# Deferring the SSD branch's Strassen-style operand sums behind a DRAM read-back, with all z columns moved into paired products and some loads and adds moved to the GpSimd queue

A Trainium2 kernel in Tile, reviewed for correctness before it was run.

## The reference

~~~python
import jax, jax.numpy as jnp
from jax import lax
import numpy as np
D_MODEL = 1024
BATCH = 1
SEQ = 1024
DEPTH = 1
CHUNK = 64
EPS = 1e-6
SSD_EXPAND = 2
SSD_INNER = SSD_EXPAND * D_MODEL
SSD_HEAD_DIM = 64
SSD_HEADS = SSD_INNER // SSD_HEAD_DIM
SSD_GROUPS = 4
SSD_HPG = SSD_HEADS // SSD_GROUPS
SSD_STATE = 128
SSD_CONV = 4
SSD_XBC = SSD_INNER + 2 * SSD_GROUPS * SSD_STATE
SCONV_DIM = D_MODEL
SCONV_K = 3
FFN_HIDDEN = ((8 * D_MODEL + 767) // 768) * 256
IN_SIZES = (SSD_INNER, SSD_XBC, SSD_HEADS, SCONV_DIM, SCONV_DIM, SCONV_DIM, D_MODEL, D_MODEL)
IN_DIM = sum(IN_SIZES)
IN_SPLITS = tuple(int(v) for v in np.cumsum(IN_SIZES)[:-1])
kernel_name = 'hybrid_ssd_shortconv_gated_block'
def rmsnorm(x, w):
    x32 = x.astype(jnp.float32)
    y = x32 * lax.rsqrt(jnp.mean(x32 * x32, axis=-1, keepdims=True) + EPS)
    return (y * w.astype(jnp.float32)).astype(x.dtype)
def causal_depthwise_conv(x, w):
    k = w.shape[0]
    return lax.conv_general_dilated(
        x, w[:, None, :].astype(x.dtype), window_strides=(1,), padding=[(k - 1, 0)],
        dimension_numbers=('NWC', 'WIO', 'NWC'), feature_group_count=x.shape[-1])
def ssd_chunked_scan(x, dt, a, bm, cm):
    bsz, seqlen = x.shape[0], x.shape[1]
    nc = seqlen // CHUNK
    def to_chunks(t):
        return jnp.moveaxis(t.reshape((bsz, nc, CHUNK) + t.shape[2:]), 1, 0)
    causal = jnp.tril(jnp.ones((CHUNK, CHUNK), dtype=bool))[None, :, :, None, None]
    def step(state, inp):
        xc, dtc, bc, cc = inp
        acum = jnp.cumsum(dtc * a, axis=1)
        seg = acum[:, :, None] - acum[:, None, :]
        decay = jnp.exp(jnp.where(causal, seg, -jnp.inf))
        cb = jnp.einsum('blgn,bsgn->blsg', cc, bc)
        xdt = xc * dtc[..., None]
        scores = cb[..., None] * decay
        y_diag = jnp.einsum('blsgr,bsgrp->blgrp', scores, xdt)
        y_off = jnp.einsum('blgn,bgrpn->blgrp', cc, state) * jnp.exp(acum)[..., None]
        to_end = jnp.exp(acum[:, -1:] - acum)
        new_state = (state * jnp.exp(acum[:, -1])[..., None, None]
                     + jnp.einsum('bsgn,bsgr,bsgrp->bgrpn', bc, to_end, xdt))
        return new_state, y_diag + y_off
    state0 = jnp.zeros((bsz, SSD_GROUPS, SSD_HPG, SSD_HEAD_DIM, SSD_STATE), jnp.float32)
    _, ys = lax.scan(step, state0, (to_chunks(x), to_chunks(dt), to_chunks(bm), to_chunks(cm)))
    return jnp.moveaxis(ys, 0, 1).reshape(x.shape)
def hybrid_mixer(h, w_in, ssd_conv_w, ssd_conv_b, dt_bias, a_log, d_skip, ssd_norm_w,
                 w_ssd_proj, sconv_w, w_sconv_proj, w_o):
    bsz, seqlen, _ = h.shape
    u = h @ w_in
    z, xbc, dt_raw, s_b, s_c, s_x, g_a, g_b = jnp.split(u, IN_SPLITS, axis=-1)
    xbc = jax.nn.silu(causal_depthwise_conv(xbc, ssd_conv_w) + ssd_conv_b)
    xs, bm, cm = jnp.split(xbc, (SSD_INNER, SSD_INNER + SSD_GROUPS * SSD_STATE), axis=-1)
    xs32 = xs.astype(jnp.float32).reshape(bsz, seqlen, SSD_GROUPS, SSD_HPG, SSD_HEAD_DIM)
    dt = jax.nn.softplus(dt_raw.astype(jnp.float32) + dt_bias.astype(jnp.float32))
    dt = dt.reshape(bsz, seqlen, SSD_GROUPS, SSD_HPG)
    a = -jnp.exp(a_log.astype(jnp.float32)).reshape(SSD_GROUPS, SSD_HPG)
    bm32 = bm.astype(jnp.float32).reshape(bsz, seqlen, SSD_GROUPS, SSD_STATE)
    cm32 = cm.astype(jnp.float32).reshape(bsz, seqlen, SSD_GROUPS, SSD_STATE)
    y = ssd_chunked_scan(xs32, dt, a, bm32, cm32)
    y = y + d_skip.astype(jnp.float32).reshape(SSD_GROUPS, SSD_HPG)[..., None] * xs32
    y = y.reshape(bsz, seqlen, SSD_INNER) * jax.nn.silu(z.astype(jnp.float32))
    yg = y.reshape(bsz, seqlen, SSD_GROUPS, SSD_INNER // SSD_GROUPS)
    yg = yg * lax.rsqrt(jnp.mean(yg * yg, axis=-1, keepdims=True) + EPS)
    y = (yg.reshape(bsz, seqlen, SSD_INNER) * ssd_norm_w.astype(jnp.float32)).astype(h.dtype)
    branch_a = y @ w_ssd_proj
    v = causal_depthwise_conv(s_c * s_x, sconv_w)
    branch_b = (s_b * v) @ w_sconv_proj
    merged = jax.nn.sigmoid(g_a) * branch_a + jax.nn.sigmoid(g_b) * branch_b
    return merged @ w_o
def swiglu(h, w_gate, w_up, w_down):
    return (jax.nn.silu(h @ w_gate) * (h @ w_up)) @ w_down
def setup_inputs(seed: int = 0) -> dict:
    key = jax.random.key(seed)
    ks = jax.random.split(key, 20)
    f32 = jnp.float32
    def nrm(k, shape, scale):
        return jax.random.normal(k, shape, f32) * scale
    x = jax.random.normal(ks[0], (BATCH, SEQ, D_MODEL), f32)
    dt_init = jnp.exp(jax.random.uniform(ks[5], (DEPTH, SSD_HEADS), f32, np.log(1e-3), np.log(1e-1)))
    dt_bias = dt_init + jnp.log(-jnp.expm1(-dt_init))
    return {
        'x': x,
        'norm_mix_w': 1.0 + nrm(ks[1], (DEPTH, D_MODEL), 0.05),
        'w_in': nrm(ks[2], (DEPTH, D_MODEL, IN_DIM), D_MODEL ** -0.5),
        'ssd_conv_w': nrm(ks[3], (DEPTH, SSD_CONV, SSD_XBC), SSD_CONV ** -0.5),
        'ssd_conv_b': nrm(ks[4], (DEPTH, SSD_XBC), 0.01),
        'dt_bias': dt_bias,
        'a_log': jnp.log(jax.random.uniform(ks[6], (DEPTH, SSD_HEADS), f32, 1.0, 16.0)),
        'd_skip': 1.0 + nrm(ks[7], (DEPTH, SSD_HEADS), 0.1),
        'ssd_norm_w': 1.0 + nrm(ks[8], (DEPTH, SSD_INNER), 0.05),
        'w_ssd_proj': nrm(ks[9], (DEPTH, SSD_INNER, D_MODEL), SSD_INNER ** -0.5),
        'sconv_w': nrm(ks[10], (DEPTH, SCONV_K, SCONV_DIM), SCONV_K ** -0.5),
        'w_sconv_proj': nrm(ks[11], (DEPTH, SCONV_DIM, D_MODEL), SCONV_DIM ** -0.5),
        'w_o': nrm(ks[12], (DEPTH, D_MODEL, D_MODEL), D_MODEL ** -0.5),
        'norm_ffn_w': 1.0 + nrm(ks[13], (DEPTH, D_MODEL), 0.05),
        'w_gate': nrm(ks[14], (DEPTH, D_MODEL, FFN_HIDDEN), D_MODEL ** -0.5),
        'w_up': nrm(ks[15], (DEPTH, D_MODEL, FFN_HIDDEN), D_MODEL ** -0.5),
        'w_down': nrm(ks[16], (DEPTH, FFN_HIDDEN, D_MODEL), FFN_HIDDEN ** -0.5),
        'final_norm_w': 1.0 + nrm(ks[17], (D_MODEL,), 0.05),
    }
def reference(x, norm_mix_w, w_in, ssd_conv_w, ssd_conv_b, dt_bias, a_log, d_skip, ssd_norm_w,
              w_ssd_proj, sconv_w, w_sconv_proj, w_o, norm_ffn_w, w_gate, w_up, w_down,
              final_norm_w):
    h = x
    for i in range(DEPTH):
        h = h + hybrid_mixer(rmsnorm(h, norm_mix_w[i]), w_in[i], ssd_conv_w[i], ssd_conv_b[i],
                             dt_bias[i], a_log[i], d_skip[i], ssd_norm_w[i], w_ssd_proj[i],
                             sconv_w[i], w_sconv_proj[i], w_o[i])
        h = h + swiglu(rmsnorm(h, norm_ffn_w[i]), w_gate[i], w_up[i], w_down[i])
    return rmsnorm(h, final_norm_w)
_drawn_inputs = setup_inputs
def setup_inputs(seed=0):
    import zlib
    import numpy as np
    out = dict(_drawn_inputs(seed))
    spreads = {}
    factors = {'ssd_conv_b': 8.0}
    for name, (base, spread) in spreads.items():
        noise = np.random.default_rng([zlib.crc32(name.encode()), seed]).standard_normal(out[name].shape)
        drawn = base * np.exp(spread * noise) if base else spread * noise
        out[name] = __import__('jax').numpy.asarray(drawn.astype(out[name].dtype))
    for name, factor in factors.items():
        out[name] = (out[name] * factor).astype(out[name].dtype)
    return out
~~~

## The kernel before

This version passed the check below.

Parts that the change does not touch are left out, as marked.

~~~python
from contextlib import ExitStack
import concourse.bass as bass
import concourse.tile as tile
from concourse import mybir
from concourse._compat import with_exitstack
from concourse.masks import make_identity, make_upper_triangular
F32 = mybir.dt.float32
F32R = mybir.dt.float32r
AF = mybir.ActivationFunctionType
ALU = mybir.AluOpType
P = 128
S = 1024
D = 1024
KT = D // P
NT = S // P
G = 4
HPG = 8
H = G * HPG
NS = 128
INNER = 2048
XBC0 = INNER
B0 = XBC0 + INNER
# ... lines 23 to 29 left out
FH = 2816
FT = FH // P
EPS = 1e-6
NPAGES = 47
@with_exitstack
def hybrid_block(ctx: ExitStack, tc: tile.TileContext, x, nmw, w_in, cw, cb, dtb, alog, dsk, snw,
                 wssd, scw, wsc, wo, nfw, wg, wu, wd, fnw, out):
    nc = tc.nc
    ET = mybir.EngineType
# ... lines 39 to 41 left out
    cp = ctx.enter_context(tc.tile_pool(name="cp", bufs=1))
    pp = ctx.enter_context(tc.tile_pool(name="pp", bufs=NPAGES))
    sp = ctx.enter_context(tc.tile_pool(name="sp", bufs=2))
    sm = ctx.enter_context(tc.tile_pool(name="sm", bufs=8, space=bass.MemoryType.PSUM))
    dr = ctx.enter_context(tc.tile_pool(name="dr", bufs=1, space=bass.MemoryType.DRAM))
# ... lines 47 to 50 left out
    def page(s, shape=(P, 1024), dt=F32):
        return pp.tile(list(shape), dt, tag="pg", name=nm(s))
    def bank(s):
        return sm.tile([P, 512], F32, tag="sm", name=nm(s))
    HB = (P, 2, 512)
    def split(src, s, shape, neg=False):
# ... lines 57 to 64 left out
        return hi, lo
    def mm3(o, lh, ll, rh, rl, first, last):
        nc.tensor.matmul(o, lh, rh, start=first, stop=False)
        nc.tensor.matmul(o, lh, rl, start=False, stop=False)
        nc.tensor.matmul(o, ll, rh, start=False, stop=last)
    ident = cp.tile([P, P], F32, name="ident")
    make_identity(nc, ident)
    caus = cp.tile([P, P], F32, name="caus")
    make_upper_triangular(nc, caus, val=1.0, diag=True)
    ones = cp.tile([P, 1], F32, name="ones")
    nc.vector.memset(ones, 1.0)
    epst = cp.tile([P, 1], F32, name="epst")
    nc.vector.memset(epst, EPS)
    def rstd_of(ssq, n, s):
        shp = list(ssq.shape)
        v = sp.tile(shp, F32, tag="rv", name=nm(s + "v"))
        nc.vector.tensor_scalar(v, ssq, 1.0 / n, EPS, op0=ALU.mult, op1=ALU.add)
        r = sp.tile(shp, F32, tag="rr", name=nm(s + "r"))
        nc.scalar.activation(r, v, AF.Sqrt)
        nc.vector.reciprocal(r, r)
        q = sp.tile(shp, F32, tag="rq", name=nm(s + "q"))
# ... lines 86 to 99 left out
    def rows_acc(src, s):
        return src, [], sp.tile([P, len(src)], F32, tag="ssq", name=nm(s + "ss"))
# ... lines 102 to 130 left out
    class Slab:
        def __init__(self, src, shape, s="w"):
            self.src, self.shape, self.s = src, shape, s
            self.st = self.hl = None
        def load(self, eng=None):
            if self.st is None:
                self.st = page(self.s + "s", self.shape)
                (eng or nc.sync).dma_start(self.st, self.src)
        def split(self):
# ... lines 140 to 143 left out
            return self.hl
    def wslab(w, c0, cols=P, r0=0):
        return Slab(w[r0:r0 + D, c0:c0 + cols].rearrange("(k p) f -> p k f", p=P), (P, KT, cols))
    def wrows(w, r0, n, c0, cols):
# ... lines 148 to 168 left out
    LD, LS = 3, 1
    def run(jobs):
        slabs = [j[0] for j in jobs]
        for i, (slab, pe, ev) in enumerate(jobs):
# ... lines 173 to 180 left out
            del wh, wl
    def every(gen):
        for _ in gen:
            pass
    xt = [page("x") for _ in range(NT)]
    wdt_s = sp.tile([P, KT * H], F32, tag="eb", bufs=3, name="wdts").rearrange("p (k h) -> p k h", h=H)
    warm = cp.tile([P, 1], F32, name="warm")
# ... lines 188 to 201 left out
    d2 = cp.tile([16, 2], F32, name="d2")
    dtbc = cp.tile([H, 1], F32, name="dtbc")
    al = cp.tile([P, 1], F32, name="al")
# ... lines 205 to 209 left out
    rd = sp.tile([P, 512], F32, tag="st", name="rd")[:16, 0:P].rearrange("a (b c) -> a b c", c=64)
    cols = cp.tile([P, 192], F32, name="cols")
# ... lines 212 to 218 left out
    ac_d = dr.tile([NT, H, P], F32, name="ac_d")
    e_d = dr.tile([NT, H, P], F32, name="e_d")
    xbc_g = [dr.tile([6 * P, S], F32, name=f"xbc_g{i}") for i in range(G)]
    z_g = [dr.tile([512, S], F32, name=f"z_g{i}") for i in range(G)]
    z_d = [z_g[i // 4][i % 4 * P:i % 4 * P + P, :] for i in range(16)]
    b12_d = dr.tile([2, P, 2, 512], F32, name="b12_d")
    y_g = [dr.tile([512, S], F32, name=f"y_g{i}") for i in range(G)]
    v_g = [dr.tile([512, S], F32, name=f"v_g{i}") for i in range(2)]
# ... lines 227 to 229 left out
    ga_a, gb_a = dr.tile([D, S], F32, name="ga_a"), dr.tile([D, S], F32, name="gb_a")
    ga_d = [ga_a[i * P:i * P + P, :] for i in range(KT)]
    gb_d = [gb_a[i * P:i * P + P, :] for i in range(KT)]
    rs_d = [dr.tile([4, P], F32, name=f"rs_d{i}") for i in range(2 * G)]
    dtt = cp.tile([P, NT, H], F32, name="dtt")
    wdt = cp.tile([P, NT, H], F32, name="wdt")
    pac = cp.tile([P, NT, H], F32, name="pac")
    V = nc.vector
    def time_steps(ps):
        a = cp.tile([P, 1], F32, name="a")
# ... lines 240 to 317 left out
    def prep_eb(j):
        g, c = items[j]
        if c > 0:
            eb = bufs["e", j] = sp.tile([P, 4, P], F32, tag="eb", bufs=3, name=nm("eb"))
# ... lines 322 to 324 left out
    def prep2(j):
        g, c = items[j]
        ab = bufs[j]
        if 0 < c < NT - 1:
            bufs["c", j] = cd = sp.tile([P, HPG], F32, tag=f"cd{j % 2}", name=nm("cd"))
# ... lines 330 to 339 left out
    def part1(j):
# ... lines 341 to 365 left out
        if not last:
            bh = sp.tile([P, P], F32R, tag="bh", name=nm("bh"))
# ... lines 368 to 373 left out
        cbm = sp.tile([P, P], F32, tag="cbm", name=nm("cbm"))
        V.tensor_mul(cbm, pcb[:, 0:P], caus)
        if not last:
            bl = sp.tile([P, P], F32R, tag="bl", name=nm("bl"))
# ... lines 378 to 389 left out
    def part2(j):
# ... lines 391 to 397 left out
        if not last:
            ns = sp.tile([P, HPG * 64], F32, tag="st", name=nm("st"))
# ... lines 400 to 407 left out
        if not last:
# ... lines 409 to 411 left out
            if c == 0:
                nc.scalar.activation(ns, pst, AF.Copy)
            else:
                V.tensor_add(ns, ns, pst)
# ... lines 416 to 427 left out
        if c % 4 == 3:
            norms.append(norm(g, c // 4, *cur.pop(j // 4)["y"]))
        if j + 2 < len(items):
            prep_eb(j + 2)
    def norm(g, hf, y0, y1):
        ys, o = (y0, y1), slice(hf * 512, hf * 512 + 512)
        for i in range(2):
            z = page("z", HB)
            nc.sync.dma_start(z, z_g[g][256 * i:256 * i + 256, o].rearrange("(r p) l -> p r l", p=P))
            if i == 0:
                zs = z
        yield
        yield
        for y, z in zip(ys, (zs, z)):
            V.tensor_mul(y, y, z)
        yield
        yield
        sa, sb = page("sa", HB), page("sa", HB)
        nc.scalar.activation(sa, y0, AF.Square)
        nc.scalar.activation(sb, y1, AF.Square)
# ... lines 448 to 459 left out
        prt = bank("prt")
        nc.tensor.transpose(prt[:4, :P], rs, ident)
        rst = sp.tile([4, P], F32, tag="rst", name=nm("rst"))
        nc.scalar.activation(rst, prt[:4, :P], AF.Copy)
        rd_ = rs_d[2 * g + hf]
        nc.gpsimd.dma_start(rd_, rst)
        rbc = page("rbc", (P, 512))
        nc.gpsimd.dma_start(rbc, rd_.rearrange("c l -> (c l)").partition_broadcast(P))
        for _ in range(4):
            yield
        for r in range(4):
            z = ys[r // 2][:, r % 2]
            V.scalar_tensor_tensor(z, z, snc(4 * g + r), rbc, op0=ALU.mult, op1=ALU.mult)
            if r % 2:
                yield
                if hf == 0 or r > 1:
                    nc.gpsimd.dma_start(y_g[g][128 * (r - 1):128 * (r + 1), o].rearrange("(r p) l -> p r l", p=P),
                                      ys[r // 2])
        if hf == 0:
            kept[g] = ys
            return
        b11, b21 = kept.pop(g)
        b12, b22 = ys
        t1, t2 = page("s1", HB), page("s2", HB)
        for t, a, b, f in ((t1, b11, b12, "T1"), (t2, t1, b22, "T2"), (b12, b12, b22, "T3"), (b21, b21, t2, "T4")):
            V.tensor_add(t, a, b)
            nc.gpsimd.dma_start(yt_d[f][256 * g:256 * g + 256, :].rearrange("(k p) f -> p k f", p=P), t)
            yield
    def scans():
        def step_norms():
            for n in norms[::-1]:
                if next(n, 0) == 0:
                    norms.remove(n)
        def one(f, j):
            f(j)
            step_norms()
        want(0, 0)
        want(0, 2)
        prep(0)
        prep(1)
        prep_eb(1)
        yield
        prep2(0)
        for j in range(len(items)):
            one(part1, j)
            yield
            if j > 0:
# ... lines 507 to 513 left out
    def conv_silu(i):
        def f(u):
# ... lines 516 to 518 left out
            for sh in (1, 2, 3):
                V.scalar_tensor_tensor(acc[:, sh:], u[:, :S - sh], cwc(3 - sh, i), acc[:, sh:],
                                       op0=ALU.mult, op1=ALU.add)
                if sh < 3:
                    yield
            del u
            nc.scalar.activation(acc, acc, AF.Silu)
            nc.scalar.dma_start(xbc_d[i], acc)
            yield
        return f
    def silu_z(i):
        def f(u):
            nc.scalar.activation(u, u, AF.Silu)
            nc.scalar.dma_start(z_d[i], u)
            yield
        return f
# ... lines 535 to 541 left out
    def conv_sx(j):
        def f(u):
# ... lines 544 to 546 left out
            v = held[j] = page("v")
            nc.scalar.activation(v, sc, AF.Copy, scale=scc(2, j))
            yield
            for sh in (1, 2):
                V.scalar_tensor_tensor(v[:, sh:], sc[:, :S - sh], scc(2 - sh, j), v[:, sh:],
                                       op0=ALU.mult, op1=ALU.add)
                yield
        return f
    def conv_sb(j):
        def f(u):
            v = held.pop(j)
            V.tensor_mul(v, u, v)
            nc.sync.dma_start(v_d[j], v)
# ... lines 560 to 563 left out
    def gate_raw(dst):
        hold = []
        def f(ps, hf):
            if hf == 0:
                hold.append(page("gt"))
# ... lines 569 to 572 left out
    NEG_A, NEG_B = (1, 3, 4, 5, 7), (1, 2, 4, 6, 7)
    A_OF = {1: "A11", 2: "A12", 3: "S4", 4: "A22", 5: "S1", 6: "S2", 7: "S3"}
    B_OF = {1: "B11", 2: "B21", 3: "B22", 4: "T4", 5: "T1", 6: "T2", 7: "T3"}
    ORDER = (1, 2, 6, 5, 7, 3, 4)
    def mmc(o, lh, ll, rh, rl, first, last):
        nc.tensor.matmul(o, lh, rh, start=first, stop=False, skip_group_check=True)
        nc.tensor.matmul(o, lh, rl, start=False, stop=False, skip_group_check=True)
# ... lines 580 to 602 left out
    def weight_forms(s, kind, kh):
        return {f"{kind}{i}": dr.tile([kh * P, 576], F32, name=f"{s}_d{i}")[:, 0:512] for i in range(1, 5)}
    FU = FT // 2
# ... lines 606 to 625 left out
    class Chunk:
        def __init__(self, g, n, k, w):
            self.g, self.n, self.k, self.w = g, n, k, w
            self.last = k + w == g.kh
            self.raw = self.ops = None
        def load(self):
            self.raw = []
            for f, of, s in ((self.g.fa, A_OF, "ca"), (self.g.fb, B_OF, "cb")):
# ... lines 634 to 662 left out
    class Gemm:
        def __init__(self, kh, fa, fb, order, neg, ev, first=None):
            self.kh, self.fa, self.fb, self.order, self.neg, self.ev, self.first = kh, fa, fb, order, neg, ev, first
            self.chain = {}
# ... lines 667 to 690 left out
    T = {}
# ... lines 692 to 696 left out
    def half_b(name, k):
        h, l = T[name][k // 2]
        return h[:, k % 2, :], l[:, k % 2, :]
    class Pair:
        def __init__(self, c0, done):
            self.done = done
            self.y, self.x = wslab(w_in, c0), wslab(w_in, c0 + P)
            self.ops, self.hl = {}, {}
        def sums(self, what):
# ... lines 706 to 718 left out
        def hi(self, what):
# ... lines 720 to 724 left out
            self.hl[what] = t
            nc.scalar.activation(t[0], self.source(what), AF.Copy)
        def lo(self, what):
            h, l = self.hl.pop(what)
            V.tensor_sub(l, self.source(what), h.bitcast(F32))
            if what in ("A1", "S4"):
# ... lines 731 to 734 left out
        def pe(self, n):
            ah, al = self.ops.pop(n)
            if n == 1:
                self.b = bank("pb")
# ... lines 739 to 741 left out
            for k in range(4):
                bh, bl = half_b(B_OF[n], k)
                mmc(o, ah[:, k], al[:, k], bh, bl, k == 0 and n in (1, 2, 5), k == 3 and n in (2, 3, 4))
        def ev(self, n):
            lo, hi = slice(0, 512), slice(512, 1024)
            if n == 1:
                self.u1 = page("u")
                nc.scalar.activation(self.u1[:, lo], self.b, AF.Copy)
            elif n == 2:
                V.tensor_add(self.u1[:, lo], self.u1[:, lo], self.d)
            elif n == 6:
                nc.scalar.activation(self.u1[:, hi], self.b, AF.Copy)
            elif n == 5:
                self.u2 = page("u")
                nc.scalar.activation(self.u2[:, hi], self.d, AF.Copy)
            elif n == 7:
                V.tensor_add(self.u2[:, hi], self.u2[:, hi], self.b)
            elif n == 3:
                V.tensor_add(self.u1[:, hi], self.u1[:, hi], self.d)
                side.append(self.done[0](self.u1))
                self.u1 = self.d = None
            else:
                nc.scalar.activation(self.u2[:, lo], self.b, AF.Copy)
                side.append(self.done[1](self.u2))
                self.u2 = self.b = None
    z_pairs = [Pair(i * P, (silu_z(i), silu_z(i + 1))) for i in range(0, 12, 2)]
    x_pairs = [Pair(XBC0 + i * P, (conv_silu(i), conv_silu(i + 1))) for g in range(G)
               for i in (4 * g, 4 * g + 2)]
    bc_pairs = [Pair(XBC0 + i * P, (conv_silu(i), conv_silu(i + 1))) for i in (16, 18, 20, 22)]
    sc_pairs = [Pair(c0 + j * P, (f(j), f(j + 1))) for j in (0, 2, 4, 6)
                for c0, f in ((SC0, conv_sc), (SX0, conv_sx), (SB0, conv_sb))]
    first = z_pairs[:3]
    rest_p = []
    conv_p = [bc_pairs[0], bc_pairs[2], x_pairs[0], x_pairs[1], x_pairs[2], x_pairs[3], bc_pairs[1], bc_pairs[3]] + \
        x_pairs[4:]
    free_p = sc_pairs + z_pairs[3:]
    while conv_p or free_p:
        if conv_p:
            rest_p.append(conv_p.pop(0))
        if free_p:
            rest_p.append(free_p.pop(0))
    pairs = first + rest_p
    NF = len(first)
    slots = [(p, n) for n in (1, 2, 5, 6, 7, 3, 4) for p in first] + \
        [(p, n) for p in rest_p for n in ORDER]
    STAGES = {1: ((2, "A1", 3), (0, "A1", 2)), 2: (), 6: ((1, "S3", 3), (1, "S2", 3), (2, "S2", 3), (0, "S2", 2)),
              5: ((1, "S1", 3), (2, "S1", 3), (0, "S1", 2)), 7: ((1, "S4", 3), (2, "S4", 3), (0, "S4", 2)), 3: (),
              4: ((2, "A2", 4), (0, "A2", 3))}
    when = {}
    for i, (p, n) in enumerate(slots):
        for stage, what, d in STAGES[n]:
            if p not in first or what not in ("S3", "A1"):
                when.setdefault(i - d, []).append((stage, i, p, what))
        if p in first and n == 5:
            when.setdefault(i - 4, []).append((1, i, p, "S3"))
    def make(i):
        for stage, _, p, what in sorted(when.pop(i, []), key=lambda e: e[:2]):
            (p.lo, p.sums, p.hi)[stage](what)
    loaded = [0]
    def load_pairs(n):
        while loaded[0] < min(n, len(pairs)):
            pairs[loaded[0]].y.load()
            pairs[loaded[0]].x.load()
            loaded[0] += 1
    def slot(i):
        p, n = slots[i]
        p.pe(n)
        p.ev(n)
    z_held = []
    def z_raw(i):
        def f(ps, hf):
            if hf == 0:
                z_held.append((i, page("gt")))
            nc.scalar.activation(z_held[-1][1][:, hf * 512:hf * 512 + 512], ps, AF.Copy)
            if hf and len(z_held) == 2:
                for k, t in z_held:
                    nc.scalar.activation(t, t, AF.Silu)
                    nc.scalar.dma_start(z_d[k], t)
                z_held.clear()
        return f
    direct = [(wslab(w_in, i * P), z_raw(i)) for i in range(12, 16)]
    for j in range(KT):
        direct += [(wslab(w_in, GA0 + j * P), gate_raw(ga_d[j])), (wslab(w_in, GB0 + j * P), gate_raw(gb_d[j]))]
    scan_steps = scans()
    turn, SCAN_STEPS = [0, 0], 2 * G * NT + 1
    def pump_scan(n=1):
        for _ in range(n):
            next(scan_steps, None)
    def direct_hi(slab):
        slab.load()
        slab.hl = page("wh", slab.shape, F32R), page("wl", slab.shape, F32R)
        nc.scalar.activation(slab.hl[0], slab.st, AF.Copy)
    def direct_lo(slab):
        V.tensor_sub(slab.hl[1], slab.st, slab.hl[0].bitcast(F32))
        slab.st = None
    def direct_tile(i):
        slab, ev = direct[i]
        wh, wl = slab.hl
        slab.hl = None
        for hf in range(2):
            ps = bank("pr")
            for k in range(KT):
                bh, bl = half_b(f"B{k // 4 + 1}{hf + 1}", k % 4)
                mm3(ps, wh[:, k, :], wl[:, k, :], bh, bl, k == 0, k == KT - 1)
                turn[0] += 1
                due = turn[0] * SCAN_STEPS // (len(direct) * 2 * KT - 4)
                if due > turn[1]:
                    turn[1] = due
                    pump_scan()
                if k % 8 == 5:
                    pump_aux()
                if i + 1 < len(direct) and (hf, k) == (0, 1):
                    direct_hi(direct[i + 1][0])
                if i + 1 < len(direct) and (hf, k) == (0, 7):
                    direct_lo(direct[i + 1][0])
                if i + 2 < len(direct) and (hf, k) == (0, 2):
                    direct[i + 2][0].load()
            ev(ps, hf)
    TO = {1: (0, 0), 2: (0, 0), 6: (0, 1), 5: (1, 1), 7: (1, 1), 3: (0, 1), 4: (1, 0)}
    class Merge:
        def __init__(self, gd, plus):
            self.gd, self.plus = gd, plus
            self.c, self.g = {}, {}
        def first(self, c):
            n = c.n
            if n not in (2, 7, 3, 4):
                return
            i, j = TO[n]
            if c.k == 0:
                self.g[i, j] = [page("gt", HB) for _ in range(2)]
                for m in range(2):
                    cols_of(self.gd[512 * i + 256 * m:512 * i + 256 * m + 256, :], j, 2)(self.g[i, j][m])
# ... lines 874 to 876 left out
        def ev(self, n, m, o):
            i, j = TO[n]
            if n in (1, 6, 5) and m == 0:
                self.c[i, j] = [page("mc", HB) for _ in range(2)]
            if n == 4:
                t = self.g[i, j][m // 2]
                V.scalar_tensor_tensor(t[:, m % 2, :], t[:, m % 2, :], -1.0, o, op0=ALU.mult, op1=ALU.mult)
                self.c[i, j] = self.g[i, j]
            else:
                t = self.c[i, j][m // 2][:, m % 2, :]
                if n in (1, 6, 5):
                    nc.scalar.activation(t, o, AF.Copy, scale=1.0 if i == j else -1.0)
                else:
                    (V.tensor_add if i == j else V.tensor_sub)(t, t, o)
            if m == 3 and n in (2, 7, 3, 4):
                side.append(self.gated(n, i, j))
        def gated(self, n, i, j):
            if n == 4:
# ... lines 895 to 925 left out
    my = Merge(ga_a, mv.c)
    def a_raw(w, at):
        return lambda f, k, n: blk(w, at(int(f[2]) - 1, k), n, int(f[1]) - 1)
    def fa_v(f, k, n):
# ... lines 930 to 938 left out
    def fb_y(f, k, n):
        if f[0] == "T":
            return wfrm(yt_d, f, k, n)
        return cols_of(y_g[k // 2][256 * (int(f[1]) - 1):256 * int(f[1]), :], int(f[2]) - 1, n)
    A_IN_C = {"A11": (0, 0), "A12": (1, 0), "A22": (1, 1)}
    def fa_o(f, k, n, now=False):
        return my.c[A_IN_C.get(f, f)][k // 2] if now else None
    def fb_o(f, k, n):
        return wfrm(wo_d, f, k, n) if f[0] == "T" else blk(wo, 4 * (int(f[1]) - 1) + k, n, int(f[2]) - 1)
    h1 = [None] * NT
    hn = [None] * NT
    sq1 = cp.tile([P, NT, 2], F32, name="sq1")
# ... lines 951 to 964 left out
    def h1_rows(half, act):
        ts = range(4 * half, 4 * half + 4)
        s = sp.tile([P, 4], F32, tag="ssq", name=nm("hss"))
# ... lines 968 to 972 left out
        return rows
    gv = Gemm(4, fa_v, fb_v, ORDER, NEG_A, mv.ev, mv.first)
    gy = Gemm(8, fa_y, fb_y, ORDER, NEG_A, my.ev, my.first)
    go = Gemm(4, fa_o, fb_o, (1, 5, 6, 3, 2, 7, 4), NEG_B, ev_o, first_o)
    ms = Stream(gv, gy, go)
    h1_d = [dr.tile([P, D], F32, name=f"h1_d{i}") for i in range(NT)]
    u_d = [dr.tile([P, FU, 512], F32, name=f"u_d{i}") for i in range(7)]
    U_AT = {"A11": 0, "A12": 1, "A22": 2, "S1": 3, "S2": 4, "S3": 5, "S4": 6}
    def ffn_phase():
        T = {}
        nfn = cp.tile([P, KT], F32, name="nfn")
        V.tensor_scalar_mul(nfn, nfc, -1.0)
        def put(name, pages):
            T[name] = []
            for pg in pages:
                T[name].append(split(pg, "t", HB))
                yield
        def wcol(half, k):
            return (nfn if half == k // 4 else nfc)[:, k:k + 1]
        raw0, raw1 = ([], []), ([], [])
        def first_half():
            rows0 = h1_rows(0, (3,))
            yield
            yield
            yield from fill(rows0, raw0, 0, wcol)
            yield from put("B11", raw0[0])
            yield from put("B21", raw0[1])
        def second_half(rows):
            yield from fill(rows, raw1, 1, wcol)
            t1 = [page("t1", HB) for _ in range(2)]
            for k in range(2):
                V.tensor_add(t1[k], raw1[0][k], raw0[0][k])
            t2 = [page("t2", HB) for _ in range(2)]
            for k in range(2):
                V.scalar_tensor_tensor(t2[k], raw1[1][k], -1.0, t1[k], op0=ALU.mult, op1=ALU.subtract)
            raw0[0].clear()
            every(put("T2", t2))
            yield
            every(put("T1", t1))
            yield
            for k in range(2):
                V.tensor_add(raw1[0][k], raw1[1][k], raw1[0][k])
            every(put("T3", raw1[0]))
            yield
            every(put("B22", raw1[1]))
            yield
            for k in range(2):
                V.tensor_sub(raw0[1][k], raw0[1][k], t2[k])
            every(put("T4", raw0[1]))
            yield
        later = []
        def unit(u):
            raw, opd, cur = {}, {}, {}
            MADE = {"A11": ("A11", None), "A12": ("A12", None), "A22": ("A22", None), "S1": ("A21", "A22"),
                    "S2": ("A11", "S1"), "S3": ("A11", "A21"), "S4": ("A12", "S2")}
            def block(f, t, j, w):
                i, l = int(f[1]), int(f[2])
                c = (u + (i - 1) * FU) * P
                return t[:, :, j, :], w[(l - 1) * 512:l * 512, c:c + P].rearrange("(k p) f -> p k f", p=P)
            def load(f):
                t = raw[f] = page("ws", (P, 4, 2, P))
                first, second = MADE[f]
                for j, w in enumerate((wg, wu)):
                    nc.sync.dma_start(*block(first, t, j, w))
                if second in raw and second[0] == "S":
                    nc.gpsimd.dma_start(t, raw[second], accum_op=ALU.add)
                elif second is not None:
                    for j, w in enumerate((wg, wu)):
                        nc.gpsimd.dma_start(*block(second, t, j, w), accum_op=ALU.add)
            def prep(n):
                opd[n] = split(raw[A_OF[n]], "w", (P, 4, 2, P))
            def pe(n):
                h, l = opd.pop(n)
                if n == 1:
                    cur["b"] = [bank("fb") for _ in range(2)]
                if n in (2, 5):
                    cur["d"] = [bank("fd") for _ in range(2)]
                for m in range(2):
                    o = cur["b" if n in (1, 6, 7, 4) else "d"][m]
                    for k in range(4):
                        th, tl = T[B_OF[n]][k // 2]
                        mmc(o, h[:, k, m, :], l[:, k, m, :], th[:, k % 2, :], tl[:, k % 2, :],
                            k == 0 and n in (1, 2, 5), k == 3 and n in (2, 3, 4))
            def gated(c, out):
                nc.scalar.activation(c[:, 0, :], c[:, 0, :], AF.Silu)
                V.tensor_mul(out, c[:, 0, :], c[:, 1, :])
            def ev(n):
                b, d = cur.get("b"), cur.get("d")
                if n == 1:
                    cur["c11"] = page("c", HB)
                    for m in range(2):
                        nc.scalar.activation(cur["c11"][:, m, :], b[m], AF.Copy, scale=-1.0)
                elif n == 2:
                    cur["ua"], cur["ub"] = page("ua", HB), page("ub", HB)
                    c = cur.pop("c11")
                    for m in range(2):
                        V.tensor_add(c[:, m, :], c[:, m, :], d[m])
                    gated(c, cur["ua"][:, 0, :])
                elif n == 6:
                    cur["c12"] = page("c", HB)
                    for m in range(2):
                        nc.scalar.activation(cur["c12"][:, m, :], b[m], AF.Copy, scale=-1.0)
                elif n == 5:
                    c = cur["c22"] = page("c", HB)
                    for m in range(2):
                        nc.scalar.activation(c[:, m, :], d[m], AF.Copy)
                elif n == 7:
                    c = cur.pop("c22")
                    for m in range(2):
                        V.tensor_add(c[:, m, :], c[:, m, :], b[m])
# ... lines 1083 to 1172 left out
        sq = cp.tile([P, NT, 2], F32, name="sqf")
# ... lines 1174 to 1192 left out
        def rstd2_of(ssq, b):
            shp = list(ssq.shape)
            r = sp.tile(shp, F32, tag="rr", name=nm("fr"))
            nc.scalar.activation(r, ssq, AF.Sqrt, scale=1.0 / D, bias=b)
            v = sp.tile(shp, F32, tag="fv", name=nm("fv"))
            V.tensor_scalar(v, ssq, 1.0 / D, b, op0=ALU.mult, op1=ALU.add)
            V.reciprocal(r, r)
            q = sp.tile(shp, F32, tag="rq", name=nm("fq"))
# ... lines 1201 to 1204 left out
        def finish(ms):
            s = sp.tile([P, len(ms), 1], F32, tag="fss", name=nm("fss"))
# ... lines 1207 to 1237 left out
        for gen in later:
            every(gen)
        fb.append(page("fb"))
        while ds.at < len(ds.chunks) - 3:
            q = ds.at
            if q == 0:
                nc.sync.dma_start(fb[0], fnw.partition_broadcast(P))
# ... lines 1245 to 1250 left out
            c = ds.step()
            if c.last and c.n == 7:
                side.append(scaled())
            if c.last and c.n == 3:
                side.append(half_done())
            pump(3 if c.n == 4 else 1)
        drain()
        tail = ds.chunks[ds.at:]
        ds.ahead(len(ds.chunks), len(ds.chunks))
        known = sp.tile([P, 4], F32, tag="rv", name=nm("fk"))
        V.tensor_scalar(known.unsqueeze(2), sq[:, 4:8, 1:2], 1.0 / D, EPS, op0=ALU.mult, op1=ALU.add)
        def fin(m):
            t = 4 + m
            r = rstd2_of(sq[:, t, 0:1], known[:, m:m + 1])
            nc.scalar.activation(fo[t][:, 512:1024], h1[t][:, 512:1024], AF.Copy, scale=r)
            out_rows(t, r, 0)
            if m < 3:
# ... lines 1268 to 1271 left out
        for m in range(4):
# ... lines 1273 to 1275 left out
            fin(m)
    first[0].y.load()
    loaded[0] = NF
    steps_ps, wdt_hl = [], []
    def wdt_split():
        for d in range(2):
            t = sp.tile([P, 512], F32R, tag="st", name=nm("wdt"))
            wdt_hl.append(t[:, 0:KT * H].rearrange("p (k h) -> p k h", h=H))
        nc.scalar.activation(wdt_hl[0], wdt_s, AF.Copy)
        V.tensor_sub(wdt_hl[1], wdt_s, wdt_hl[0].bitcast(F32))
    def steps_pe(hf, part):
        wh, wl = wdt_hl
        if part == 0:
            steps_ps.append(bank("ts"))
        names = ((("B11",), ("B21",)), (("B11", "T1"), ("B22",)))[hf][part]
        todo = [(n, k) for n in names for k in range(4)]
        for j, (n, k) in enumerate(todo):
            bh, bl = half_b(n, k)
            kw = 4 * part + k
            mmc(steps_ps[hf][:H], wh[:, kw, :], wl[:, kw, :], bh, bl, j == 0 and part == 0,
                j == len(todo) - 1 and part == 1)
    a0 = rows_acc(xt[0:4], "x")
    rows_sq_on("a", a0, "x")
    more_loads(4)
    rows_sq_on("v", a0, "x")
    rows_sq_on("a", a0, "x")
    more_loads(6)
    first[1].y.load(nc.scalar)
    nc.scalar.dma_start(wdt_s, w_in[:, DT0:DT0 + H].rearrange("(k p) f -> p k f", p=P))
    rows_sq_on("v", a0, "x")
    a1 = rows_acc(xt[4:8], "x")
    del xt
    for p in first:
        p.x.load(nc.gpsimd)
    small_loads()
    pc = bank("pc")
    nc.tensor.transpose(pc[:, 0:96], ra, ident[:96, :96])
    nc.tensor.transpose(pc[:, 96:176], rb, ident[:80, :80])
    nc.scalar.activation(cols[:, 0:176], pc[:, 0:176], AF.Copy)
    del consts, ra, rb
    first[2].y.load(nc.scalar)
    r0 = rows_scale(*a0, act=(3,), parts=2)
    raw0, raw1 = ([], []), ([], [])
    turned = {}
    def turn_rows(rows, k):
        pt = turned[k] = bank("pt")
        for i in range(4):
            nc.tensor.transpose(pt[:, i * P:(i + 1) * P], rows[i][:, k * P:(k + 1) * P], ident)
    def turned_out(raw, k):
        if k % 2 == 0:
            raw[k // 4].append(page("br", HB))
        o, pt = raw[k // 4][-1][:, k % 2, :], turned.pop(k)
        if k % 2 == 0:
            nc.scalar.activation(o, pt, AF.Copy, scale=nmc[:, k:k + 1])
        else:
            V.tensor_scalar_mul(o, pt, nmc[:, k:k + 1])
    p0, p1, p2 = first
    for k in range(4):
        turn_rows(r0, k)
# ... lines 1335 to 1340 left out
    for k in range(4, 8):
        turn_rows(r0, k)
    every(put("B11", raw0[0]))
    p0.pe(1)
    wdt_split()
# ... lines 1346 to 1357 left out
    for k in range(4, 8):
        turned_out(raw0, k)
    every(put("B21", raw0[1]))
    r1 = rows_scale(*a1, act=(3,))
    p1.ev(1)
    p2.ev(1)
    for c0, n, m in ((136, 4, 2), (152, 8, 4)):
        v3 = cols[:, c0:c0 + (16 if c0 == 136 else 24)].rearrange("p (a b) -> p a b", b=n)[:, :, 0:m]
        V.tensor_scalar_mul(v3, v3, -1.0)
    del a0, r0
    def second_half():
        t1, t2 = [[page("t1", HB) for _ in range(2)] for _ in range(2)]
        for k in range(KT):
            if k % 2 == 0:
                raw1[k // 4].append(page("br", HB))
            turn_rows(r1, k)
            pt = turned.pop(k)
            o = k % 4 // 2, k % 2
            nc.scalar.activation(raw1[k // 4][o[0]][:, o[1], :], pt, AF.Copy, scale=nmc[:, k:k + 1])
            less = (raw0[0] if k < 4 else t1)[o[0]][:, o[1], :]
            V.scalar_tensor_tensor((t1, t2)[k // 4][o[0]][:, o[1], :], pt, nmc[:, k:k + 1], less,
                                   op0=ALU.mult, op1=ALU.subtract)
            if k == 3:
                raw0[0].clear()
                for j in range(2):
                    nc.sync.dma_start(b12_d[j], raw1[0][j])
                every(put("T1", t1))
            if k == 7:
                every(put("T2", t2))
            yield
        yield
# ... lines 1389 to 1396 left out
        for k in range(2):
            V.tensor_sub(raw0[1][k], raw0[1][k], t2[k])
        every(put("T4", raw0[1]))
        raw0[1].clear()
        yield
    gen = second_half()
    turns = {3: 2, 4: 2, 5: 2, 6: 2, 7: 1, 9: 1, 11: 1, 14: 1}
    for i in range(7 * NF):
# ... lines 1405 to 1407 left out
        for _ in range(turns.get(i, 0)):
            next(gen, None)
        if i == 2 * NF - 1:
            steps_pe(0, 1)
# ... lines 1412 to 1415 left out
        if i >= 4 * NF + 2:
            pump()
    every(gen)
    def d_skip_rows():
        V.tensor_copy(rd, d2.unsqueeze(2).to_broadcast([16, 2, 64]))
# ... lines 1421 to 1426 left out
    for i in range(7 * NF, n_slots):
        slot(i)
        if i == 7 * NF + 4:
            time_steps(steps_ps)
            del steps_ps[:]
        if i == 7 * NF + 13:
            d_skip_rows()
# ... lines 1434 to 1438 left out
        if i % 3 == 0:
            next(sums, None)
        if i % 3 == 1:
            pump_aux()
        left = n_slots - 1 - i
        if left in (4, 3, 2):
            del T[{4: "T2", 3: "T1", 2: "T3"}[left]]
        if left == 9:
            b12 = [page("br", HB) for _ in range(2)]
            for k in range(2):
                nc.sync.dma_start(b12[k], b12_d[k])
        if left == 7:
            direct[0][0].load()
        if left == 4:
            every(put("B12", b12))
        if left == 3:
            direct_hi(direct[0][0])
            direct[1][0].load()
        if left == 2:
            direct_lo(direct[0][0])
            pump_scan()
    every(sums)
    del T["T4"], b12
    for i in range(len(direct)):
        ms.ahead(i - len(direct) + 4, i - len(direct) + 2)
        direct_tile(i)
    T.clear()
    while ms.at < len(gv.chunks) + len(gy.chunks):
        if ms.at == len(gv.chunks) + 3:
            while aux:
                pump_aux()
        ms.step()
        pump_scan({1: 2, 2: 2, 4: 3}.get(ms.at, 1 if ms.at < 12 else 2))
        pump(2)
        pump_aux()
    ffn_phase()
_INS = ['x', 'norm_mix_w', 'w_in', 'ssd_conv_w', 'ssd_conv_b', 'dt_bias', 'a_log', 'd_skip', 'ssd_norm_w',
        'w_ssd_proj', 'sconv_w', 'w_sconv_proj', 'w_o', 'norm_ffn_w', 'w_gate', 'w_up', 'w_down', 'final_norm_w']
_OUTS = [((1, 1024, 1024), 'float32')]
def kernel(**inputs):
    import numpy as _np
    import concourse.bacc as _bacc
    import concourse.tile as _tile
    from concourse import mybir as _mybir
    from concourse.bass_utils import run_bass_kernel_spmd as _run
    nc = _bacc.Bacc("TRN2", target_bir_lowering=False, num_devices=1)
    arrays, args = {}, []
    for name in _INS:
        a = _np.ascontiguousarray(inputs[name])
        arrays[f"in_{name}_dram"] = a
        args.append(nc.dram_tensor(f"in_{name}_dram", a.shape, _mybir.dt.from_np(a.dtype), kind="ExternalInput").ap())
    for i, (shape, dtype) in enumerate(_OUTS):
        dt = _mybir.dt.from_np(_np.dtype(dtype))
        args.append(nc.dram_tensor(f"out_{i}_dram", shape, dt, kind="ExternalOutput").ap())
# ... lines 1493 to 1497 left out
~~~

## The change

The change shortens the scan phase by taking the operand sums T1 to T4 of the first three SSD groups out of `norm` and running them later, in `late_sums`. That generator reads the normalised y blocks back from `y_g` and steps once per chunk of the v and y products. All sixteen z column blocks now go through the cheaper seven-product `Pair` path, so `z_raw` and its direct tiles disappear. One FFN operand sum becomes an accumulating DMA, and three early weight loads move from the ScalarE queue to the GpSimd queue.

~~~diff
--- before.py
+++ after.py
@@ -474,18 +474,40 @@
                 yield
                 if hf == 0 or r > 1:
                     nc.gpsimd.dma_start(y_g[g][128 * (r - 1):128 * (r + 1), o].rearrange("(r p) l -> p r l", p=P),
                                       ys[r // 2])
+        if g < G - 1:
+            return
         if hf == 0:
             kept[g] = ys
             return
-        b11, b21 = kept.pop(g)
-        b12, b22 = ys
+        yield from y_sums(g, kept.pop(g), ys)
+    def y_sums(g, y_0, y_1):
+        b11, b21 = y_0
+        b12, b22 = y_1
         t1, t2 = page("s1", HB), page("s2", HB)
         for t, a, b, f in ((t1, b11, b12, "T1"), (t2, t1, b22, "T2"), (b12, b12, b22, "T3"), (b21, b21, t2, "T4")):
             V.tensor_add(t, a, b)
             nc.gpsimd.dma_start(yt_d[f][256 * g:256 * g + 256, :].rearrange("(k p) f -> p k f", p=P), t)
             yield
+    def late_sums():
+        def back(g):
+            r = []
+            for hf in range(2):
+                r.append([page("yb", HB) for _ in range(2)])
+                for i in range(2):
+                    nc.gpsimd.dma_start(r[hf][i], y_g[g][256 * i:256 * i + 256, hf * 512:hf * 512 + 512]
+                                        .rearrange("(r p) l -> p r l", p=P))
+            return r
+        nxt = back(0)
+        yield
+        for g in range(G - 1):
+            now, nxt = nxt, None
+            for i, _ in enumerate(y_sums(g, *now)):
+                if i == 1 and g + 1 < G - 1:
+                    nxt = back(g + 1)
+                yield
+            del now
     def scans():
         def step_norms():
             for n in norms[::-1]:
                 if next(n, 0) == 0:
@@ -763,9 +785,9 @@
             else:
                 nc.scalar.activation(self.u2[:, lo], self.b, AF.Copy)
                 side.append(self.done[1](self.u2))
                 self.u2 = self.b = None
-    z_pairs = [Pair(i * P, (silu_z(i), silu_z(i + 1))) for i in range(0, 12, 2)]
+    z_pairs = [Pair(i * P, (silu_z(i), silu_z(i + 1))) for i in range(0, 16, 2)]
     x_pairs = [Pair(XBC0 + i * P, (conv_silu(i), conv_silu(i + 1))) for g in range(G)
                for i in (4 * g, 4 * g + 2)]
     bc_pairs = [Pair(XBC0 + i * P, (conv_silu(i), conv_silu(i + 1))) for i in (16, 18, 20, 22)]
     sc_pairs = [Pair(c0 + j * P, (f(j), f(j + 1))) for j in (0, 2, 4, 6)
@@ -806,21 +828,9 @@
     def slot(i):
         p, n = slots[i]
         p.pe(n)
         p.ev(n)
-    z_held = []
-    def z_raw(i):
-        def f(ps, hf):
-            if hf == 0:
-                z_held.append((i, page("gt")))
-            nc.scalar.activation(z_held[-1][1][:, hf * 512:hf * 512 + 512], ps, AF.Copy)
-            if hf and len(z_held) == 2:
-                for k, t in z_held:
-                    nc.scalar.activation(t, t, AF.Silu)
-                    nc.scalar.dma_start(z_d[k], t)
-                z_held.clear()
-        return f
-    direct = [(wslab(w_in, i * P), z_raw(i)) for i in range(12, 16)]
+    direct = []
     for j in range(KT):
         direct += [(wslab(w_in, GA0 + j * P), gate_raw(ga_d[j])), (wslab(w_in, GB0 + j * P), gate_raw(gb_d[j]))]
     scan_steps = scans()
     turn, SCAN_STEPS = [0, 0], 2 * G * NT + 1
@@ -1005,14 +1015,14 @@
             t2 = [page("t2", HB) for _ in range(2)]
             for k in range(2):
                 V.scalar_tensor_tensor(t2[k], raw1[1][k], -1.0, t1[k], op0=ALU.mult, op1=ALU.subtract)
             raw0[0].clear()
+            for k in range(2):
+                nc.gpsimd.dma_start(raw1[0][k], raw1[1][k], accum_op=ALU.add)
             every(put("T2", t2))
             yield
             every(put("T1", t1))
             yield
-            for k in range(2):
-                V.tensor_add(raw1[0][k], raw1[1][k], raw1[0][k])
             every(put("T3", raw1[0]))
             yield
             every(put("B22", raw1[1]))
             yield
@@ -1299,10 +1309,11 @@
     more_loads(4)
     rows_sq_on("v", a0, "x")
     rows_sq_on("a", a0, "x")
     more_loads(6)
-    first[1].y.load(nc.scalar)
-    nc.scalar.dma_start(wdt_s, w_in[:, DT0:DT0 + H].rearrange("(k p) f -> p k f", p=P))
+    first[1].y.load(nc.gpsimd)
+    nc.gpsimd.dma_start(wdt_s, w_in[:, DT0:DT0 + H].rearrange("(k p) f -> p k f", p=P))
+    first[2].y.load(nc.gpsimd)
     rows_sq_on("v", a0, "x")
     a1 = rows_acc(xt[4:8], "x")
     del xt
     for p in first:
@@ -1312,9 +1323,8 @@
     nc.tensor.transpose(pc[:, 0:96], ra, ident[:96, :96])
     nc.tensor.transpose(pc[:, 96:176], rb, ident[:80, :80])
     nc.scalar.activation(cols[:, 0:176], pc[:, 0:176], AF.Copy)
     del consts, ra, rb
-    first[2].y.load(nc.scalar)
     r0 = rows_scale(*a0, act=(3,), parts=2)
     raw0, raw1 = ([], []), ([], [])
     turned = {}
     def turn_rows(rows, k):
@@ -1462,16 +1472,20 @@
     for i in range(len(direct)):
         ms.ahead(i - len(direct) + 4, i - len(direct) + 2)
         direct_tile(i)
     T.clear()
+    late = late_sums()
     while ms.at < len(gv.chunks) + len(gy.chunks):
         if ms.at == len(gv.chunks) + 3:
             while aux:
                 pump_aux()
         ms.step()
+        if ms.at > 3:
+            next(late, None)
         pump_scan({1: 2, 2: 2, 4: 3}.get(ms.at, 1 if ms.at < 12 else 2))
         pump(2)
         pump_aux()
+    every(late)
     ffn_phase()
 _INS = ['x', 'norm_mix_w', 'w_in', 'ssd_conv_w', 'ssd_conv_b', 'dt_bias', 'a_log', 'd_skip', 'ssd_norm_w',
         'w_ssd_proj', 'sconv_w', 'w_sconv_proj', 'w_o', 'norm_ffn_w', 'w_gate', 'w_up', 'w_down', 'final_norm_w']
 _OUTS = [((1, 1024, 1024), 'float32')]
~~~

## The check

The check is the build for the chip, then a run in the instruction-level simulator with its race detector on. The run must end, and the outputs must be finite and agree with the reference within bounds. The ways it can end:

A. it passes
B. a data race: two accesses to the same memory (SBUF, PSUM or DRAM) that nothing orders, a PSUM bank conflict among them
C. a semaphore race: a wait that different increments can meet, or an increment or clear that is not ordered with a wait and can change what the wait sees
D. deadlock or hang: instructions wait on each other for ever, whether the build finds the cycle, the simulator stops, or the run times out
E. NaN or inf turns up in an output or on the way
F. wrong values: finite, but they differ from the reference by more than the check allows
G. a read of memory that was never written or still holds another tile's data, or an access out of bounds
H. the build refuses the kernel: no space, an operand or instruction that the hardware rules do not allow, or a check of the builder such as low-precision accumulation
I. the chip stops the program with an error

## The review, before the run

**Read-back of y (least trusted).** `late_sums` replaces SBUF pages that `norm` used to keep with data read from `y_g`, so every block it reads must have been stored.

`back(g)` issues four loads per group: `y_g[g][256 * i:256 * i + 256, hf * 512:hf * 512 + 512]` for hf, i in {0, 1}. These are the quadrants B11, B21, B12 and B22.

The stores in `norm` are guarded by `if hf == 0 or r > 1:` and happen only at r = 1 and r = 3.
- hf = 0, r = 1 stores rows 0:256, columns 0:512 (B11).
- hf = 0, r = 3 stores rows 256:512, columns 0:512 (B21).
- hf = 1, r = 1 has both tests false, so nothing is stored.
- hf = 1, r = 3 stores rows 256:512, columns 512:1024 (B22).

Rows 0:256, columns 512:1024 (B12) are therefore never stored. The old code did not need them: `B_OF` names only B11, B21 and B22 raw, and B12 reached the sums through the live page in `ys`. The guard saved a useless store.

After the change, groups 0, 1 and 2 return at `if g < G - 1: return`. `back` then loads B12 from bytes of the `y_g` tile that no shown instruction writes. No dependency can repair this, because there is no writer to wait for.

The unwritten memory holds NaN. `y_sums` forms T1 = b11 + b12, T2 = T1 + b22, T3 = b12 + b22 and T4 = b21 + T2. If the read went through, all four would carry the NaN into `yt_d`, `gy`, the merge and the output. The first bad event is the DMA read in `back(0)` with hf = 1, i = 0. Group 3 still uses its live pages and is sound.

**Order of the sums against `gy`.** `late_sums` has 1 + 3·4 = 13 yields and is stepped from `ms.at` = 4, so it reaches the last around `ms.at` = 16. In `ORDER` the first T form is product 6, after products 1 and 2 of `gy`. The chunk widths are not shown, so a T load issued ahead of its store is a smaller, open suspicion.

**Page slots.** `now` holds four pages, `t1` and `t2` two, and the early `back(g + 1)` four more: ten of 47 at the peak. The old `kept` pages for groups 0 to 2 are released. The sums depend only on finished stores, and `del now` drops references. A slot deadlock is possible but not indicated.

**z columns.** `range(0, 16, 2)` gives eight pairs; three stay in `first` and five go to `free_p`. Blocks 12 to 15 are covered once, and `direct` shrinks to 16 gate tiles. `turn` and `ms.ahead` use `len(direct)`, so they rescale. The z stores of group 3 are now traced near the end of the slots, before that group's norm is due late in the direct tiles. The `side` queue pumping is partly hidden.

**FFN T3.** `raw1[0][k]` gains `raw1[1][k]` by an accumulating GpSimd DMA. Accumulation belongs on that queue, as the Trainium skill's "DMA: Bandwidth & Descriptors" states. `t1` reads `raw1[0]` before it, and `put("T3", raw1[0])` reads afterwards; Tile tracks both pages. `raw1[1]` is only read. `unit` already uses the same SBUF-to-SBUF form. Safe.

**Moved loads.** `first[1].y`, `first[2].y` and `wdt_s` only change queue and position. No cast or transpose is involved. Safe.

**PSUM.** The `bank` usage and start flags of `Pair.pe` are unchanged. The removed `z_raw` path shared `direct_tile` with the gates, which is untouched.

**Numerics.** Apart from B12, the sums have the same operands and order in fp32. The four z blocks move to the seven-product form already accepted for the others.

Chances: A 3%, B 2%, C 1%, D 4%, E 36%, F 2%, G 50%, H 1%, I 1%.

Forecast: G

## The result

The version produced NaN or inf.

~~~text
NonfiniteError: y_g0_123 has 131072 nan elements, 100%
~~~

## The repair

A later version passed the same check. Against the failing version:

~~~diff
--- before.py
+++ after.py
@@ -466,19 +466,19 @@
         rbc = page("rbc", (P, 512))
         nc.gpsimd.dma_start(rbc, rd_.rearrange("c l -> (c l)").partition_broadcast(P))
         for _ in range(4):
             yield
         for r in range(4):
             z = ys[r // 2][:, r % 2]
             V.scalar_tensor_tensor(z, z, snc(4 * g + r), rbc, op0=ALU.mult, op1=ALU.mult)
             if r % 2:
                 yield
-                if hf == 0 or r > 1:
+                if hf == 0 or r > 1 or g < G - 1:
                     nc.gpsimd.dma_start(y_g[g][128 * (r - 1):128 * (r + 1), o].rearrange("(r p) l -> p r l", p=P),
                                       ys[r // 2])
         if g < G - 1:
             return
         if hf == 0:
             kept[g] = ys
             return
         yield from y_sums(g, kept.pop(g), ys)
     def y_sums(g, y_0, y_1):
~~~

## Why

**The fault.** The change turned a skipped store into a missing one. The store in `norm` is guarded by a line that the change left alone:

`if hf == 0 or r > 1:`

The enclosing loop reaches this line only when `r % 2` is true, so at r = 1 and r = 3. The four cases for one group are:
- hf = 0, r = 1 stores rows 0:256, columns 0:512 (B11).
- hf = 0, r = 3 stores rows 256:512, columns 0:512 (B21).
- hf = 1, r = 1 fails both tests and stores nothing.
- hf = 1, r = 3 stores rows 256:512, columns 512:1024 (B22).

Rows 0:256, columns 512:1024 (B12) of every `y_g[g]` are left unwritten.

Before the change nothing read that block from DRAM. `B_OF` uses only B11, B21 and B22 raw, and the sums took B12 from the live pages (`b12, b22 = ys`).

The change adds `if g < G - 1: return`, so groups 0, 1 and 2 no longer hand their pages on. Instead `back(g)` loads all four blocks from `y_g[g]`. With hf = 1 and i = 0 it reads rows 0:256, columns 512:1024, which is the block with no writer.

**The message.** The simulator fills unwritten memory with NaN. The tool names `y_g0_123`, which fits the tile named `f"y_g{i}"` for group 0, the first that `late_sums` reads.

The whole tile has 512 · 1024 = 524288 elements. The reported 131072 is 256 · 512, exactly one block, and all of it is NaN. This fits a check on the operand of one load rather than on the whole tile. An earlier load of B11 or B21, both stored, would not give such a count.

**Why nothing ordered it.** Tile derives waits from accesses that exist. Here there is no write for the load to depend on, so no wait could help.

**The repair.** One line changes:

`if hf == 0 or r > 1 or g < G - 1:`

For g = 0, 1 and 2 the hf = 1, r = 1 store is now issued, so `back` reads real data behind a write that Tile can track. Group 3 still skips it, correctly, because it passes its live pages to `y_sums`. This cures the fault: the missing values are stored, and no check is silenced.

The repair does not touch the eight z pairs, the accumulating DMA for T3, the moved loads or the stepping of `late_sums`. They had no part in the failure, and the repaired version passes with them.

**Not settled.** The message does not name the instruction or the block. Block B12 follows from the guard and from the one-line repair. How far the NaN would have travelled through `yt_d` and `gy` was not run.

## On a chip

In the printed code no instruction writes the block, so on a chip the load would fetch whatever that DRAM held, and all four sums of groups 0 to 2 would be built on it, giving wrong values with no missing wait to blame. This rests on the code; what such DRAM would contain is not shown.

## The review in hindsight

The review found the cause and chose another letter: it forecast G, and the result is E. The deciding step was to list the stores behind `if hf == 0 or r > 1:` for each hf and r, and to compare that list with the four loads in `back`. It named the exact load, "the DMA read in `back(0)` with hf = 1, i = 0", which agrees with the tile and the element count in the message.

The flaw is in the last step, from cause to letter. The review wrote "The unwritten memory holds NaN" and traced that NaN into T1 to T4, yet gave G 50% and E 36%. Its own sentence points to how the fault shows itself: the simulator fills never-written memory with NaN, so a read of it can surface as a nonfinite value.

The smaller suspicion, a T load of `gy` issued ahead of its store, is answered by the repaired version, which passes with the stepping of `late_sums` unchanged.

## What to carry to other kernels

When a consumer moves from a live on-chip page to a copy read back from DRAM, list every block the new read covers and find the store for each, trip by trip. A guard that skips a store was written for the old set of readers, so re-check it whenever a reader is added. Automatic dependency tracking cannot help where there is no write at all. In this simulator never-written DRAM can surface as NaN, and a NaN count equal to one block's size points to the missing store.
